# A change to a kernel

A Trainium2 kernel in raw Bass. Each change is traced through the code before it is run; then its result is given, and at the end why.

## The inputs

From the reference program:

~~~python
D_MODEL = 1024
BATCH = 1
SEQ = 512
DEPTH = 1
DEC_BATCH = 8
DEC_SEQ = 4
PAST_LEN = 4096
PAGE_SIZE = 128
RET_HEADS = 4
RET_QK_DIM = D_MODEL // 8
RET_V_DIM = D_MODEL // 4
RET_CHUNK = 128
RET_THETA = 10000.0
RET_QK = RET_HEADS * RET_QK_DIM
RET_V = RET_HEADS * RET_V_DIM
ATT_GROUPS = ((128, 1), (512, 4), (2048, 16))
N_GROUPS = 3
ATT_HEADS = 4
ATT_HEAD_DIM = 64
ROPE_DIM = ATT_HEAD_DIM // 4
ROPE_THETA = 500000.0
BAND_BLOCK = 128
ATT_W = N_GROUPS * ATT_HEADS * ATT_HEAD_DIM
ATT_OUT = ATT_HEADS * ATT_HEAD_DIM
D_FF = 2816
CONV_W = 3
EPS = 1e-6
IN_WIDTHS = (RET_QK, RET_QK, RET_V, RET_V, ATT_W, ATT_W, ATT_W, D_MODEL, D_MODEL)
D_IN = 2 * RET_QK + 2 * RET_V + 3 * ATT_W + 2 * D_MODEL
kernel_name = 'hybrid_retention_dilated_attn_convffn_step'
F32 = jnp.float32
_drawn_inputs = setup_inputs
def setup_inputs(seed: int = 0) -> dict:
    key = jax.random.key(seed)
    ks = jax.random.split(key, 24)
    nrm = jax.random.normal
    L = DEPTH
    def gain(k):
        return 1.0 + 0.02 * nrm(k, (L, D_MODEL), F32)
    def win_len(w):
        return min(w, PAST_LEN)
    return {
        'x_prompt': nrm(ks[0], (BATCH, SEQ, D_MODEL), F32),
        'x_sample': nrm(ks[1], (DEC_BATCH, DEC_SEQ, D_MODEL), F32),
        'cache_kv_g0': nrm(ks[2], (L, DEC_BATCH, win_len(ATT_GROUPS[0][0]), 2, ATT_HEADS, ATT_HEAD_DIM), F32),
        'cache_kv_g1': nrm(ks[3], (L, DEC_BATCH, win_len(ATT_GROUPS[1][0]), 2, ATT_HEADS, ATT_HEAD_DIM), F32),
        'cache_kv_g2': nrm(ks[4], (L, DEC_BATCH, win_len(ATT_GROUPS[2][0]), 2, ATT_HEADS, ATT_HEAD_DIM), F32),
        'state_ret': 0.5 * nrm(ks[5], (L, DEC_BATCH, RET_HEADS, RET_QK_DIM, RET_V_DIM), F32),
        'state_conv': nrm(ks[6], (L, DEC_BATCH, CONV_W - 1, 2 * D_FF), F32),
        'norm_mix_pre': gain(ks[7]),
        'w_in': nrm(ks[8], (L, D_MODEL, D_IN), F32) * D_MODEL ** -0.5,
        'w_branch_ret': nrm(ks[9], (L, RET_V, D_MODEL), F32) * RET_V ** -0.5,
        'w_branch_attn': nrm(ks[10], (L, ATT_OUT, D_MODEL), F32) * ATT_OUT ** -0.5,
        'w_out': nrm(ks[11], (L, D_MODEL, D_MODEL), F32) * D_MODEL ** -0.5,
        'norm_mix_post': gain(ks[12]),
        'norm_ffn_pre': gain(ks[13]),
        'w_ffn_up': nrm(ks[14], (L, D_MODEL, 2 * D_FF), F32) * D_MODEL ** -0.5,
        'conv_w': nrm(ks[15], (L, CONV_W, 2 * D_FF), F32) * CONV_W ** -0.5,
        'conv_b': 0.02 * nrm(ks[16], (L, 2 * D_FF), F32),
        'w_ffn_down': nrm(ks[17], (L, D_FF, D_MODEL), F32) * D_FF ** -0.5,
        'norm_ffn_post': gain(ks[18]),
    }
def setup_inputs(seed=0):
    import zlib
    import numpy as np
    out = dict(_drawn_inputs(seed))
    spreads = {}
    factors = {'norm_mix_post': 3.51, 'norm_ffn_pre': 2.754, 'conv_b': 3.427, 'norm_ffn_post': 5.004}
    for name, (base, spread) in spreads.items():
        noise = np.random.default_rng([zlib.crc32(name.encode()), seed]).standard_normal(out[name].shape)
        drawn = base * np.exp(spread * noise) if base else spread * noise
        out[name] = __import__('jax').numpy.asarray(drawn.astype(out[name].dtype))
    for name, factor in factors.items():
        out[name] = (out[name] * factor).astype(out[name].dtype)
    return out
~~~

## The kernel

This version passes the check below. Parts that the changes do not touch are left out, as marked.

~~~python
import math
from contextlib import ExitStack
import numpy as np
import concourse.bass as bass
from concourse import mybir
D = 1024
KT = D // 128
SEQ = 512
NB = 8
DT = 4
TS = NB * DT
NTOK = SEQ + TS
HALF = NTOK // 2
TILES = 5
PAST = 4096
RH, DK, DV, CHUNK = 4, 128, 256, 128
GROUPS = ((128, 1), (512, 4), (2048, 16))
NG, AH, HD = 3, 4, 64
DFF = 2816
FT = DFF // 128
EPS = 1e-6
SLOT = 1024
NEG = -1e30
S_RET, S_ATT, S_RG, S_GB, S_GA, S_BA = 0, 16, 34, 42, 58, 66
S_OUT = S_BA + 2
S_UP = S_OUT + 8
S_DN = S_UP + 2 * FT
NSLOT = S_DN + FT
BA_W = 256
BLOCKS = ([(S_RET + 4 * n, 4, 2, 512) for n in range(4)] + [(S_ATT + 4 * n, 4, 2, 512) for n in range(4)]
          + [(S_ATT + 16, 2, 4, 256)] + [(S_RG + 4 * n, 4, 2, 512) for n in range(2)]
# ... lines 32 to 37 stand in the diff
    return slice(128 * i, 128 * i + rows(i))
# ... lines 39 to 44 stand in the diff
    order = []
    for i in range(TILES):
        for half in range(2):
            order.append((("x", i, half), 5 + (2 * i + half) % 3))
    turned = lambda b: [(("t", b, i), 5 + i % 3) for i in range(TILES)]
# ... lines 50 to 61 left out
    for st in range(17):
        if st:
            order += [(("pt", st - 1, j), 4 + j) for j in range(turns(st - 1))]
            if st % 2 == 0:
                order.append((("o", st // 2 - 1), 7))
# ... lines 67 to 75 stand in the diff
        out[key] = (bank, seen.get(bank, 0))
        seen[bank] = seen.get(bank, 0) + 1
    return out
USES = psum_uses()
# ... lines 80 to 86 left out
    out, at = {}, 0
# ... lines 88 to 144 left out
def build_layer(nc, a, o):
    F, R = mybir.dt.float32, mybir.dt.float32r
# ... lines 147 to 149 left out
    def sb(name, at, shape, dt=F):
        return nc.alloc_sbuf_tensor_at(name, shape, dt, offset=base + 4 * at)
    T1h = sb("T1h", 0, [128, KT, NTOK], R)
    T1l = sb("T1l", 4352, [128, KT, NTOK], R)
    T1s = sb("T1s", 8704, [128, KT, TS])
    wraw = sb("wraw", 9216, [128, 2, SLOT])
    whi = sb("whi", 11264, [128, 2, SLOT], R)
    wlo = sb("wlo", 13312, [128, 2, SLOT], R)
# ... lines 158 to 168 left out
    ss_n, rt_n, rs_n = (col(90 + 15 * k, 15) for k in range(3))
    eps = col(135, 1)
    ss_h = col(136, 5)
    assert CR_N <= 2304
    X = (STAT + 144 + 7) // 8 * 8
    ATT = X + 17168
    SCR = ATT + 10368
    END = (229368 - base) // 4
# ... lines 177 to 190 left out
    avs = sb("av_s", ATT + 9600, [128, 768])
    xin = sb("xin", ATT, [128, TILES, D])
    gpre = sb("gpre", ATT + 5120, [128, D])
    xn = sb("xn", ATT + 6144, [128, 2, D])
    junk = sb("junk", ATT + 8192, [128, D])
    at = SCR
    tmp_s = sb("tmp_s", at, [128, 512]); at += 512
# ... lines 198 to 214 left out
    at = SCR
# ... lines 216 to 218 left out
    aoh = sb("aoh", at, [128, 2, NTOK], R); at += 2 * NTOK
    aol = sb("aol", at, [128, 2, NTOK], R); at += 2 * NTOK
# ... lines 221 to 227 left out
    sga = sb("sga", X, [128, KT, NTOK])
    kvv = (sb("kvv0", ATT + 6528, [128, 3, DT, 256]), sb("kvv1", X + 4352, [128, 3, DT, 256]),
           sb("kvv2", V0 + 4352, [128, 3, DT, 256]))
    srow = sb("srow", X + 7808, [128, NG, 160])
    at = SCR
    pad0 = sb("pad0", at, [128, 256]); at += 256
    pad1 = sb("pad1", at, [128, 2, 1024]); at += 2048
    pnew = sb("pnew", at, [128, NG, 128]); at += 384
# ... lines 236 to 240 left out
    MT = ATT
    mTh = sb("mTh", MT, [128, KT, NTOK], R)
    mTl = sb("mTl", MT + 4352, [128, KT, NTOK], R)
    mTs = sb("mTs", MT + 8704, [128, KT, TS])
    mtmp = sb("mtmp", SCR, [128, 3, NTOK])
    xo = sb("xo", X, [128, TILES, D])
    xr = sb("xr", X + 5120, [128, TILES, D])
    gpost = sb("gpost", X + 10240, [128, D])
    gffn = sb("gffn", X + 11264, [128, D])
# ... lines 250 to 255 stand in the diff
    U0 = X + 30464
    UW = 2 + SEQ + NB * 6
    CW = UW - 2
    ub = sb("u", U0, [128, 2, 2, UW])
# ... lines 260 to 263 left out
    fo = sb("fo", 0, [128, TILES, D])
# ... lines 265 to 277 left out
    P = [ctx.enter_context(nc.psum_tensor(f"bank{n}", [128, 512], F)) for n in range(8)]
    def sem(name):
        return ctx.enter_context(nc.semaphore(name))
    w_raw = [sem(f"w_raw{n}") for n in range(2)]
    w_hi, w_lo, w_used, w_seen = sem("w_hi"), sem("w_lo"), sem("w_used"), sem("w_seen")
    b_full = sem("b_full")
    b_free = [sem(f"b_free{i}") for i in range(TILES)]
    a_free = [sem(f"a_free{n}") for n in range(2)]
    bank_full = {n: sem(f"bank_full{n}") for n in range(4, 8)}
    bank_free = {n: sem(f"bank_free{n}") for n in range(4, 8)}
    split_hi = sem("split_hi")
    x_in = [sem(f"x_in{i}") for i in range(TILES)]
    x_again = [sem(f"x_again{i}") for i in range(TILES)]
# ... lines 291 to 309 left out
    kv_in = [sem(f"kv_in{n}") for n in range(9)]
    q_in = [sem(f"q_in{n}") for n in range(3)]
    s_step, pads_ready, qbd_ready, v_used, s_probs = (sem("s_step"), sem("pads_ready"), sem("qbd_ready"),
# ... lines 313 to 318 stand in the diff
    conv_done, tail_done, head_ready, conv_tap = sem("conv_done"), sem("tail_done"), sem("head_ready"), sem("conv_tap")
    gelu_done, f_done, f_hi, f_lo = sem("gelu_done"), sem("f_done"), sem("f_hi"), sem("f_lo")
    half_sq, half_bias, x_scaled = sem("half_sq"), sem("half_bias"), sem("x_scaled")
# ... lines 322 to 325 left out
    def emptied(eng, key):
        bank, n = USES[key]
        eng.wait_ge(bank_free[bank], n + 1)
    def filled(eng, key):
# ... lines 330 to 335 stand in the diff
    qs_dram = nc.dram_tensor("sample_queries", [TS, 768], F).ap()
    new_kv_dram = nc.dram_tensor("sample_keys_values", [TS, 2, 768], F).ap()
    up_loop = 2 * FT // 4
# ... lines 339 to 394 left out
    def _(pool):
# ... lines 396 to 501 left out
        for g in range(NG):
            for hp in range(2):
                for par in range(2):
                    dst = qbd[64 * par:64 * par + 64, g, hp, :].rearrange("p (n h) -> p n h", h=4)[:, :, 2 * hp + par]
                    last = nc.gpsimd.tensor_copy(dst, aqT[64 * par:64 * par + 64, 2 * g + hp, SEQ:NTOK])
        last.then_inc(qbd_ready, 1)
# ... lines 508 to 514 stand in the diff
                pool.wait_ge(s_step, 48)
                pool.wait_ge(a_free[1], 8)
            place = kvv[n % 9 // 3][:, n % 3]
            if g == 0:
                pool.dma_start(place[:, 0, :], kv_dram[0][0, b, :, 1].rearrange("n h d -> n (h d)")
                               ).then_inc(kv_in[n % 9], 16)
            else:
                src = kv_dram[g][0, b].rearrange("(n r) c h d -> n r c (h d)", r=GROUPS[g][1])[:, 0:DT, 1]
                pool.dma_start(place, src).then_inc(kv_in[n % 9], 16)
# ... lines 524 to 526 left out
        nc.gpsimd.memset(pad0[:], 0.0).then_inc(pads_ready, 1)
        nc.gpsimd.memset(pad1[:], 0.0).then_inc(pads_ready, 1)
# ... lines 529 to 535 stand in the diff
            r = rows(i)
            pool.dma_start(xr[0:r, i, :], a["x_prompt"][0, 128 * i:128 * i + 128, :] if i < 4 else
# ... lines 538 to 550 stand in the diff
        pool.sem_inc(tail_done, 4)
        with pool.Fori(0, up_loop) as it:
            for q in range(2):
                for j in range(2):
                    tile = it * 2 + (q + FT * j)
                    u_s = ub[:, q, j, 2 + SEQ:].rearrange("p (b t) -> p b t", t=6)
# ... lines 557 to 580 left out
    def _(act):
        steps = [0]
        def step(ins):
            steps[0] += 1
            ins.then_inc(act_step, 1)
# ... lines 586 to 599 stand in the diff
        def tile_end(bi, i):
            if i == 3:
# ... lines 602 to 621 stand in the diff
                for w, scale in scales:
                    ins = nc.scalar.activation(dst(i)[:, at_:at_ + w], P[i][:, at_:at_ + w], ACT.Copy, scale=scale)
                    at_ += w
                ins.then_inc(b_free[i], 1)
# ... lines 626 to 643 left out
        def half_squares(first_bi, x, junk_, base):
            for i in range(TILES):
                r = rows(i)
                if base + i:
                    act.wait_ge(half_sq, base + i)
                act.wait_ge(b_free[i], first_bi + 1)
                nc.scalar.activation(junk_[0:r, 0:512], x[0:r, i, 0:512], ACT.Square, accum_out=ss_h[0:r, i:i + 1]
                                     ).then_inc(half_sq, 1)
# ... lines 652 to 658 stand in the diff
                    tile_end(bi, i)
                    src = P[i][:, :]
                else:
                    act.wait_ge(b_free[4], bi + 1)
                    src = x[0:r, 4, 512:1024]
                nc.scalar.activation(junk_[0:r, 0:512], src, ACT.Square, accum_out=ss_n[0:r, at_ + i:at_ + i + 1]
                                     ).then_inc(squared, 1)
                act.wait_ge(squared, i + 1)
                nc.scalar.activation(rt_n[0:r, at_ + i:at_ + i + 1], ss_n[0:r, at_ + i:at_ + i + 1], ACT.Sqrt, scale=1.0 / D,
                                     bias=ss_h[0:r, i:i + 1]).then_inc(rooted, 1)
# ... lines 669 to 694 left out
        sample_dst = {
            BLK_RQ: RBq[0:TS, 4, :], BLK_RK: RBk[0:TS, 4, :], BLK_RV: vs[0:TS, 0:512], BLK_RV + 1: vs[0:TS, 512:1024],
            BLK_AQ: RBq[0:TS, 4, :], BLK_AQK: RBq[0:TS, 4, :], BLK_AK: RBq[0:TS, 4, :],
            BLK_AV: avs[0:TS, 0:512], BLK_AV2: avs[0:TS, 512:768],
        }
# ... lines 700 to 720 left out
        for bi in range(BLK_RG):
# ... lines 722 to 748 left out
        for g in range(2):
            bi = BLK_RG + g
            first, n = BLOCKS[bi][:2]
            for s in range(n - 1):
                w_split(first + s + 2)
                if g == 1 and s == 2:
                    for i in range(TILES):
                        split_evac(("r", 0, i), rTh, None, 0, i)
# ... lines 757 to 763 stand in the diff
                    dst, src = etmp[0:TS, 0, :], tmp_s[0:TS, :]
                else:
                    tile_end(bi, j - 1)
                    dst, src = etmp[:, j % 2, :], P[j - 1][:, :]
# ... lines 768 to 834 left out
        for n in range(KT):
# ... lines 836 to 839 left out
            nc.scalar.activation(sga[:, n, HALF:NTOK], P[2 * p + 1][:, 0:HALF], ACT.Tanh, scale=0.5).then_inc(a_free[p], 1)
            if n in (0, 1, 6):
                {0: sample_exp, 1: sample_turned, 6: sample_attended}[n]()
        def mix_high(n):
            act.wait_ge(mix_sum, n + 1)
# ... lines 845 to 893 stand in the diff
        def gelu(at, n):
            act.wait_ge(conv_done, at * 2 + (2 * n + 5))
# ... lines 896 to 921 left out
        first, n = BLOCKS[BLK_DN][:2]
        for s in range(2 * n):
            if s == n - 1:
                evac_block(BLK_DN, lambda i: fo[:, i, 0:512], fo[0:TS, 4, 0:512], ((512, 1.0),))
            if s == n:
# ... lines 927 to 933 stand in the diff
    @block.tensor
    def _(pe):
        mm = nc.tensor.matmul
        def open_bank(key):
            bank, n = USES[key]
            if n:
                pe.wait_ge(bank_free[bank], n)
            return P[bank], bank_full[bank]
        def turn(key, srcs, n, m=128):
            b, full = open_bank(key)
            for k, src in enumerate(srcs):
                last = nc.tensor.transpose(b[0:m, k * n:(k + 1) * n], src, ident[0:n, 0:n])
            last.then_inc(full, 1)
        def b_block(bi, Th, Tl, Ts, between=None, ready=None, operand=None, tail=1):
# ... lines 948 to 1015 left out
        def a_tile(slot, Th, Tl, kt, banks, mid=None, w0=0):
            first = None
            for half in range(2):
                if half and mid:
                    mid()
                dst = P[banks + half][:, 0:HALF]
                c = slice(HALF * half, HALF * half + HALF)
                for k in range(kt):
                    cut = slice(w0 + 128 * k, w0 + 128 * k + 128)
                    Wh, Wl = whi[:, slot % 2, cut], wlo[:, slot % 2, cut]
                    one = mm(dst, Wh, Th[:, k, c], start=k == 0, stop=False)
                    if first is None:
                        first = one
                        if w0 == 0:
                            first.then_inc(w_seen, 1)
                    mm(dst, Wh, Tl[:, k, c], start=False, stop=False)
# ... lines 1032 to 1044 stand in the diff
            for i in range(TILES):
                pe.wait_ge(rope_done, 5 * ROPE_BLOCKS.index(bi) + i + 1)
                turn(("t", bi, i), [src[0:rows(i), i, 128 * k:128 * k + 128] for k in range(4)], rows(i))
# ... lines 1048 to 1118 left out
        for bi in range(BLK_RG):
# ... lines 1120 to 1205 left out
        def sample_scores():
# ... lines 1207 to 1212 left out
                    last = mm(b[:, 32 * g:32 * g + 32], qbd[:, g, hp, :], akT[:, 2 * g + hp, SEQ:NTOK], start=hp == 0, stop=hp == 1)
            last.then_inc(full, 1)
        def sample_turn():
# ... lines 1216 to 1247 stand in the diff
            a_tile(S_GA + n, T1h, T1l, KT, 2 * (n % 2)).then_inc(w_used, 1)
            if n == 0:
                sample_scores()
# ... lines 1251 to 1293 stand in the diff
        tile = lambda t: t[:].rearrange("p (k n) -> p k n", k=FT)
        fh, fl, fs = tile(fTh), tile(fTl), tile(fTs)
# ... lines 1296 to 1307 left out
    def _(dve):
        v = nc.vector
        steps = [0]
        def step(ins):
            steps[0] += 1
            ins.then_inc(dve_step, 1)
# ... lines 1314 to 1328 stand in the diff
        rope_tiles = [0]
        def rope(bi):
            buf = RBk if bi == BLK_RK else RBq
            for i in range(TILES):
                r = rows(i)
                dve.wait_ge(b_free[i], bi + 1)
# ... lines 1335 to 1337 left out
                if bi in (BLK_RQ, BLK_RK):
# ... lines 1339 to 1344 left out
                    for side in range(2):
                        last = v.tensor_tensor(tn[:, :, side, :], x[:, :, 1 - side, :],
# ... lines 1347 to 1415 left out
        for bi in range(BLK_RG):
# ... lines 1417 to 1489 left out
        def gated(n, gate, src, out, frees):
            for half in range(2):
                c = slice(HALF * half, HALF * half + HALF)
                last = v.scalar_tensor_tensor(out[:, c], gate[:, c], 1.0, P[src + half][:, 0:HALF], ALU.add, ALU.mult)
            last.then_inc(frees, 1)
# ... lines 1495 to 1564 left out
        def mix_low(n):
            p = n % 3
# ... lines 1567 to 1586 stand in the diff
            v.tensor_scalar(ss_h[:, 0:4], ss_h[:, 0:4], 1.0 / D, EPS, ALU.mult, ALU.add)
            v.tensor_scalar(ss_h[0:TS, 4:5], ss_h[0:TS, 4:5], 1.0 / D, EPS, ALU.mult, ALU.add).then_inc(half_bias, 1)
        def scaled(out, x, i, at_, gain, signal):
            r = rows(i)
            rs = rs_n[0:r, at_ + i:at_ + i + 1]
            step(v.reciprocal(rs, rt_n[0:r, at_ + i:at_ + i + 1]))
            src = P[i][:, :] if i < 4 else x[0:r, 4, 512:1024]
            ins = v.scalar_tensor_tensor(out[0:r, 512:1024], src, rs, gain[0:r, 512:1024], ALU.mult, ALU.mult)
            if i < 4:
# ... lines 1596 to 1628 stand in the diff
        dve.sem_inc(f_lo, 1)
        with dve.Fori(0, up_loop) as it:
            for q in range(2):
                for j in range(2):
                    t1 = 2 * q + j + 1
                    dve.wait_ge(w_hi, it * 4 + (S_UP + t1 + 2))
# ... lines 1635 to 1666 left out
        first, n = BLOCKS[BLK_DN][:2]
# ... lines 1668 to 1732 left out
~~~

## The check

Each version is built for the chip and then run in the instruction-level simulator with its race detector on. The run must end, and the outputs must be finite and agree with the reference within bounds. A version can fail by a data race, a semaphore race, a deadlock, NaN or inf, wrong values, a read of memory that it has not written, or a refusal by the build. The simulator fills memory that was never written with NaN and refuses most reads of bytes that still belong to an earlier tile.

## Change 1, to the kernel above

~~~diff
--- before.py
+++ after.py
@@ -32,6 +32,10 @@
           + [(S_OUT + 4 * n, 4, 2, 512) for n in range(2)] + [(S_DN + 11 * n, 11, 2, 512) for n in range(2)])
 BLK_RQ, BLK_RK, BLK_RV, BLK_AQ, BLK_AQK, BLK_AK, BLK_AV, BLK_AV2, BLK_RG, BLK_OUT, BLK_DN = 0, 1, 2, 4, 5, 6, 7, 8, 9, 11, 13
 ROPE_BLOCKS = (BLK_RQ, BLK_RK, BLK_AQ, BLK_AQK, BLK_AK)
+NORM_ORDER = (0, 4, 1, 2, 3)
+ROOTS = {key: n + 1 for n, key in enumerate((("m", 0), ("m", 1), ("h", 0), ("m", 2), ("h", 1), ("h", 2), ("m", 3), ("h", 3), ("m", 4), ("h", 4)))}
+HEAD_COLS = {0: slice(0, 128), 1: slice(128, 256), 4: slice(256, 288), 2: slice(288, 416), 3: slice(416, 544)}
+UP_HALVES = ((0, 288), (288, 256))
 def rows(i):
     return 128 if i < 4 else TS
 def cols(i):
@@ -39,6 +43,9 @@
 def attention_blocks(qb):
     return ([(1, kb) for kb in range(qb + 1)] + [(2, kb) for kb in range(qb + 1)]
             + [(0, kb) for kb in range(max(qb - 1, 0), qb + 1)])
+def value_piece(n):
+    e, g, q = n // 12, n % 12 // 4, n % 4
+    return 2 * q + e, g
 def turns(s):
     return -(-len(attention_blocks(s // 4)) // 4)
 def psum_uses():
@@ -67,9 +74,11 @@
         if st < 15:
             order += [(("s", st + 1, g), 4 + g) for g in range(NG)]
     order += [(("st",), 4), (("sn",), 5), (("sp",), 6), (("spn",), 4), (("sv",), 7), (("so",), 5)]
-    for i in range(TILES):
+    order += [(("ba", n, half), 5 + (2 * n + half) % 3) for n in range(KT) for half in range(2)]
+    order.append((("os",), 5))
+    for p, i in enumerate(NORM_ORDER):
         for half in range(2):
-            order.append((("h2", i, half), 5 + (2 * i + half) % 3))
+            order.append((("h2", i, half), 5 + (2 * p + half) % 3))
     order += [(("cv", j), 5 + j % 3) for j in range(2 * FT // 4)]
     seen, out = {}, {}
     for key, bank in order:
@@ -250,6 +259,12 @@
     tmpn = sb("tmpn", SCR + 1200, [128, 2, D])
     hn = sb("hn", SCR + 3248, [128, 2, D])
     njunk = sb("njunk", SCR + 5296, [128, D])
+    out_split = [sb(f"out_split{n}", 2 * SLOT * n, [128, 2, SLOT], R) for n in range(4)]
+    apart_hi = {S_OUT + 4: sb("apart_hi0", ATT + 9216, [128, SLOT], R), S_OUT + 6: sb("apart_hi1", X + 12288, [128, SLOT], R),
+                S_OUT + 7: sb("apart_hi2", X + 13312, [128, SLOT], R)}
+    apart_lo = {S_OUT + 4: sb("apart_lo0", SCR + 6912, [128, SLOT], R), S_OUT + 6: sb("apart_lo1", X + 14336, [128, SLOT], R),
+                S_OUT + 7: sb("apart_lo2", X + 15360, [128, SLOT], R)}
+    assert SCR + 6912 + SLOT <= END and ATT + 9216 + SLOT <= SCR
     fTh = sb("fTh", X + 5120, [128, FT * NTOK], R)
     fTl = sb("fTl", X + 17088, [128, FT * NTOK], R)
     fTs = sb("fTs", X + 29056, [128, FT * TS])
@@ -313,6 +328,7 @@
                                                      sem("v_used"), sem("s_probs"))
     s_max, s_exp, o_row, os_hi, os_lo = (sem(n) for n in ("s_max", "s_exp", "o_row", "os_hi", "os_lo"))
     branch_done = sem("branch_done")
+    m_gated = sem("m_gated")
     mix_sum, mix_hi, mix_lo = sem("mix_sum"), sem("mix_hi"), sem("mix_lo")
     n_sq, n_rt, x2_ready, h_ready = sem("n_sq"), sem("n_rt"), sem("x2_ready"), sem("h_ready")
     u_evac = [sem(f"u_evac{n}") for n in range(2)]
@@ -330,6 +346,12 @@
         bank, n = USES[key]
         eng.wait_ge(bank_full[bank], n + 1)
         return P[bank]
+    def w_halves(s):
+        if S_OUT <= s < S_OUT + 4:
+            return out_split[s - S_OUT][:, 0, :], out_split[s - S_OUT][:, 1, :]
+        if s in apart_hi:
+            return apart_hi[s][:], apart_lo[s][:]
+        return whi[:, s % 2, :], wlo[:, s % 2, :]
     def c_sample(c):
         return c[:, 2 + SEQ:UW].rearrange("p (b t) -> p b t", t=6)[:, :, 0:4]
     w_dram, kv_dram = a["weights"], [a[f"cache_kv_g{g}"] for g in range(NG)]
@@ -508,7 +530,7 @@
         pool.wait_ge(av_out, 16 * (NG + 1))
         pool.wait_ge(w_used, S_GA)
         def load_values(n):
-            b, g = n // NG, n % NG
+            b, g = value_piece(n)
             if n >= 9:
                 pool.wait_ge(v_used, n - 8)
             elif n == 6:
@@ -529,7 +551,7 @@
         for n in range(6, 24):
             load_values(n)
         for n in range(KT):
-            pool.wait_ge(a_free[n % 2], 13 + n // 2)
+            pool.wait_ge(m_gated, n + 1)
             nc.gpsimd.tensor_tensor(mtmp[:, n % 3, :], mtmp[:, n % 3, :], mixr[:, n, :], ALU.add).then_inc(mix_sum, 1)
         pool.wait_ge(mix_lo, KT)
         for i in range(TILES):
@@ -538,13 +560,8 @@
                            a["x_sample"].rearrange("b t d -> (b t) d")).then_inc(x_again[i], 16)
         pool.dma_start(gpost[:], a["norm_mix_post"].broadcast_to([128, D])).then_inc(g2_in, 16)
         pool.dma_start(gffn[:], a["norm_ffn_pre"].broadcast_to([128, D])).then_inc(g2_in, 16)
-        for i in range(TILES):
-            r = rows(i)
-            pool.wait_ge(x_again[i], 16)
-            pool.wait_ge(x_scaled, i + 1)
-            nc.gpsimd.tensor_tensor(xo[0:r, i, :], tmpn[0:r, i % 2, :], xr[0:r, i, :], ALU.add).then_inc(x2_ready, 1)
-        filled(pool, ("h2", 4, 1))
-        emptied(pool, ("h2", 4, 1))
+        filled(pool, ("h2", NORM_ORDER[-1], 1))
+        emptied(pool, ("h2", NORM_ORDER[-1], 1))
         pool.dma_start(cvs[:], a["conv_state"]).then_inc(cvs_in, 16)
         step(nc.gpsimd.memset(ub[:], 0.0))
         pool.wait_ge(cvs_in, 16)
@@ -586,14 +603,21 @@
             act.wait_ge(act_step, steps[0])
         def w_split(s):
             act.wait_ge(w_raw[s % 2], 16 * (s // 2 + 1))
-            if s >= 2:
+            if S_OUT <= s <= S_OUT + 4:
+                act.wait_ge(w_used, S_BA)
+            elif s in (S_OUT + 5, S_UP):
+                act.wait_ge(w_used, S_BA + (1 if s == S_UP else 2))
+            elif s in (S_OUT + 6, S_OUT + 7):
+                act.wait_ge(mix_sum, KT)
+            elif s >= 2:
                 act.wait_ge(w_used, s - 1)
-            nc.scalar.activation(whi[:, s % 2, :], wraw[:, s % 2, :], ACT.Copy).then_inc(w_hi, 1)
+            nc.scalar.activation(w_halves(s)[0], wraw[:, s % 2, :], ACT.Copy).then_inc(w_hi, 1)
         def split_evac(key, Th, Ts, k0, i):
             b = filled(act, key)
             n = rows(i)
             src = b[:, 0:4 * n].rearrange("p (k n) -> p k n", k=4)
-            ins = nc.scalar.activation(Th[:, k0:k0 + 4, cols(i)], src, ACT.Copy)
+            c = cols(i) if key[0] != "h2" else HEAD_COLS[i]
+            ins = nc.scalar.activation(Th[:, k0:k0 + 4, c], src, ACT.Copy)
             if i == 4 and Ts is not None:
                 ins = nc.scalar.activation(Ts[:, k0:k0 + 4, :], src, ACT.Copy)
             ins.then_inc(split_hi, 1)
@@ -602,20 +626,20 @@
                 act.wait_ge(w_used, sum(BLOCKS[bi][:2]))
             else:
                 act.wait_ge(b_full, 4 * bi + (2, 3, 4, 0, 1)[i])
-        def sample_rows(bi, dst, scales):
-            quarter = BLOCKS[bi][3] // 4
+        def sample_rows(b, width, dst, scales):
+            quarter = width // 4
             ends, at_ = [], 0
             for w, scale in scales:
                 at_ += w
                 ends.append((at_, scale))
             for j in range(4):
                 scale = next(s for end, s in ends if quarter * (j + 1) <= end)
-                ins = nc.scalar.activation(dst[:, quarter * j:quarter * j + quarter], P[4][32 * j:32 * j + TS, 0:quarter],
+                ins = nc.scalar.activation(dst[:, quarter * j:quarter * j + quarter], b[32 * j:32 * j + TS, 0:quarter],
                                            ACT.Copy, scale=scale)
-            ins.then_inc(b_free[4], 1)
+            return ins
         def evac_block(bi, dst, sample_dst, scales):
             tile_end(bi, 4)
-            sample_rows(bi, sample_dst, scales)
+            sample_rows(P[4], BLOCKS[bi][3], sample_dst, scales).then_inc(b_free[4], 1)
             for i in range(4):
                 tile_end(bi, i)
                 at_ = 0
@@ -652,7 +676,7 @@
             act.wait_ge(half_sq, base + TILES)
             step(nc.scalar.activation(junk_[:, 0:1], eps[:, 0:1], ACT.Sqrt))
         def roots(bi, x, junk_, at_, squared, rooted):
-            act.wait_ge(half_bias, (bi - BLK_OUT) // 2 + 1)
+            act.wait_ge(half_bias, TILES + 1)
             for i in range(TILES):
                 r = rows(i)
                 if i < 4:
@@ -757,7 +781,7 @@
             tile_end(bi, 4)
             if g:
                 act.wait_ge(r_ready, 5)
-            sample_rows(bi, tmp_s[0:TS, :], ((512, 1.0),))
+            sample_rows(P[4], 512, tmp_s[0:TS, :], ((512, 1.0),)).then_inc(b_free[4], 1)
             for j in range(TILES):
                 if j == 0:
                     act.wait_ge(b_free[4], bi + 1)
@@ -845,49 +869,83 @@
             nc.scalar.activation(mTh[:, n, :], mtmp[:, n % 3, :], ACT.Copy, scale=0.5)
             nc.scalar.activation(mTs[:, n, :], mtmp[:, n % 3, SEQ:NTOK], ACT.Copy, scale=0.5).then_inc(mix_hi, 1)
         for n in range(KT):
-            if n == 4:
-                w_split(S_OUT)
+            if n in (1, 3, 5, 7):
+                w_split(S_OUT + n // 2)
             if n:
                 mix_high(n - 1)
-        w_split(S_OUT + 1)
         mix_high(KT - 1)
-        first, n = BLOCKS[BLK_OUT][:2]
-        for s in range(2 * n):
-            if s == n - 1:
-                evac_block(BLK_OUT, lambda i: xo[:, i, 0:512], xo[0:TS, 4, 0:512], ((512, 1.0),))
-            if s == n:
-                half_squares(BLK_OUT, xo, njunk, 0)
-            if s == 2 * n - 1:
-                tile_end(BLK_OUT + 1, 4)
-                sample_rows(BLK_OUT + 1, xo[0:TS, 4, 512:1024], ((512, 1.0),))
-            if s < 2 * n - 1:
-                w_split(first + s + 2)
-        roots(BLK_OUT + 1, xo, njunk, 0, n_sq, n_rt)
+        def out_evac(i):
+            tile_end(BLK_OUT, i)
+            nc.scalar.activation(xo[:, i, 0:512], P[i][:, :], ACT.Copy).then_inc(b_free[i], 1)
+        w_split(S_OUT + 4)
+        tile_end(BLK_OUT, 4)
+        sample_rows(P[4], 512, xo[0:TS, 4, 0:512], ((512, 1.0),)).then_inc(b_free[4], 1)
+        w_split(S_OUT + 5)
+        out_evac(0)
+        out_evac(1)
+        w_split(S_OUT + 6)
+        out_evac(2)
+        out_evac(3)
+        w_split(S_OUT + 7)
         for j in range(2):
             act.sem_inc(u_evac[j], 1)
-        for i in range(TILES + 1):
-            if i < TILES:
-                r = rows(i)
-                act.wait_ge(x2_ready, i + 1)
-                nc.scalar.activation(njunk[0:r], xo[0:r, i, :], ACT.Square, accum_out=ss_n[0:r, 5 + i:6 + i]).then_inc(n_sq, 1)
-                act.wait_ge(n_sq, TILES + i + 1)
-                nc.scalar.activation(rt_n[0:r, 5 + i:6 + i], ss_n[0:r, 5 + i:6 + i], ACT.Sqrt, scale=1.0 / D,
-                                     bias=eps[0:r, 0:1]).then_inc(n_rt, 1)
-            if i:
-                for half in range(2):
-                    split_evac(("h2", i - 1, half), T1h, None, 4 * half, i - 1)
-            if i == TILES - 1:
-                w_split(S_UP + 1)
+        def mixed_root(p):
+            i = NORM_ORDER[p]
+            r = rows(i)
+            act.wait_ge(b_free[i], BLK_OUT + 1)
+            nc.scalar.activation(njunk[0:r, 0:512], xo[0:r, i, 0:512], ACT.Square, accum_out=ss_h[0:r, i:i + 1]
+                                 ).then_inc(half_sq, 1)
+            if i < 4:
+                tile_end(BLK_OUT + 1, i)
+                src = P[i][:, :]
+            else:
+                b = filled(act, ("os",))
+                sample_rows(b, 512, xo[0:TS, 4, 512:1024], ((512, 1.0),)).then_inc(b_free[4], 1)
+                act.wait_ge(b_free[4], BLK_OUT + 2)
+                act.sem_inc(bank_free[5], 1)
+                src = xo[0:r, 4, 512:1024]
+            nc.scalar.activation(njunk[0:r, 512:1024], src, ACT.Square, accum_out=ss_n[0:r, i:i + 1]).then_inc(n_sq, 1)
+            act.wait_ge(n_sq, ROOTS["m", p])
+            act.wait_ge(half_bias, p + 1)
+            nc.scalar.activation(rt_n[0:r, i:i + 1], ss_n[0:r, i:i + 1], ACT.Sqrt, scale=1.0 / D, bias=ss_h[0:r, i:i + 1]
+                                 ).then_inc(n_rt, 1)
+        def hidden_root(p):
+            i = NORM_ORDER[p]
+            r = rows(i)
+            act.wait_ge(x2_ready, p + 1)
+            nc.scalar.activation(njunk[0:r], xo[0:r, i, :], ACT.Square, accum_out=ss_n[0:r, 5 + i:6 + i]).then_inc(n_sq, 1)
+            act.wait_ge(n_sq, ROOTS["h", p])
+            nc.scalar.activation(rt_n[0:r, 5 + i:6 + i], ss_n[0:r, 5 + i:6 + i], ACT.Sqrt, scale=1.0 / D, bias=eps[0:r, 0:1]
+                                 ).then_inc(n_rt, 1)
+        def hidden_hi(p):
+            for half in range(2):
+                split_evac(("h2", NORM_ORDER[p], half), T1h, None, 4 * half, NORM_ORDER[p])
+        mixed_root(0)
+        mixed_root(1)
+        hidden_root(0)
+        mixed_root(2)
+        hidden_root(1)
+        hidden_hi(0)
+        w_split(S_UP)
+        hidden_root(2)
+        mixed_root(3)
+        hidden_hi(1)
+        hidden_root(3)
+        hidden_hi(2)
+        mixed_root(4)
+        w_split(S_UP + 1)
+        hidden_root(4)
+        hidden_hi(3)
+        hidden_hi(4)
         def columns(at, n, j):
             q, t1 = n % 2, 2 * n + j + 1
             act.wait_ge(w_used, at * 2 + (S_UP + t1))
             act.wait_ge(conv_done, at * 2 + t1)
             act.wait_ge(tail_done, at * 2 + t1)
-            nc.scalar.activation(ub[:, q, j, 2:2 + HALF], P[2 * j][:, 0:HALF], ACT.Copy)
-            nc.scalar.activation(ub[:, q, j, 2 + HALF:2 + SEQ], P[2 * j + 1][:, 0:SEQ - HALF], ACT.Copy)
             u_s = ub[:, q, j, 2 + SEQ:].rearrange("p (b t) -> p b t", t=6)
-            nc.scalar.activation(u_s[:, :, 2:6], P[2 * j + 1][:, SEQ - HALF:HALF].rearrange("p (b t) -> p b t", t=4),
-                                 ACT.Copy).then_inc(u_evac[j], 1)
+            nc.scalar.activation(ub[:, q, j, 2:258], P[2 * j][:, 0:256], ACT.Copy)
+            nc.scalar.activation(u_s[:, :, 2:6], P[2 * j][:, 256:288].rearrange("p (b t) -> p b t", t=4), ACT.Copy)
+            nc.scalar.activation(ub[:, q, j, 258:2 + SEQ], P[2 * j + 1][:, 0:256], ACT.Copy).then_inc(u_evac[j], 1)
         def up_split(at, n, j):
             act.wait_ge(w_raw[j], at * 16 + 16 * ((S_UP + 2 * n + 2 + j) // 2 + 1))
             nc.scalar.activation(whi[:, j, :], wraw[:, j, :], ACT.Copy).then_inc(w_hi, 1)
@@ -927,7 +985,7 @@
                 half_squares(BLK_DN, fo, fjunk, TILES)
             if s == 2 * n - 1:
                 tile_end(BLK_DN + 1, 4)
-                sample_rows(BLK_DN + 1, fo[0:TS, 4, 512:1024], ((512, 1.0),))
+                sample_rows(P[4], 512, fo[0:TS, 4, 512:1024], ((512, 1.0),)).then_inc(b_free[4], 1)
             if first + s + 2 < NSLOT:
                 w_split(first + s + 2)
         roots(BLK_DN + 1, fo, fjunk, 10, y_sq, y_rt)
@@ -1032,13 +1090,13 @@
                     last = mm(dst, Wl, Th[:, k, c], start=False, stop=k == kt - 1)
             return last
         pe.wait_ge(ident_in, 16)
-        def turn_wide(key, src, i):
+        def turn_wide(key, src, i, par):
             for half in range(2):
-                turn((key, i, half), [src[0:rows(i), i % 2, 128 * k:128 * k + 128] for k in range(4 * half, 4 * half + 4)],
+                turn((key, i, half), [src[0:rows(i), par, 128 * k:128 * k + 128] for k in range(4 * half, 4 * half + 4)],
                      rows(i))
         def turn_input(i):
             pe.wait_ge(x_norm, i + 1)
-            turn_wide("x", xn, i)
+            turn_wide("x", xn, i, i % 2)
         T1 = (lambda k, c: T1h[:, k, c], lambda k, c: T1l[:, k, c], lambda k: T1s[:, k, :])
         def turn_block(bi):
             src = RBk if bi == BLK_RK else RBq
@@ -1216,32 +1274,34 @@
             pe.wait_ge(s_probs, 1)
             turn(("sp",), [srow[:, g, 0:128] for g in range(NG)], 128)
             turn(("spn",), [srow[:, g, 128:160] for g in range(NG)], 128, 32)
-        def sample_values(batches):
-            if 0 in batches:
+        def sample_values(e, g):
+            if e == 0 and g == 0:
                 emptied(pe, ("sp",))
                 emptied(pe, ("spn",))
                 open_bank(("sv",))
             b, full = P[7], bank_full[7]
-            for bb in batches:
-                q = bb // 2
-                dst = b[32 * q:32 * q + 32, 0:256]
-                for g in range(NG):
-                    n = NG * bb + g
-                    pe.wait_ge(kv_in[n % 9], 16 * (n // 9 + 1))
-                    place = kvv[n % 9 // 3][:, n % 3]
-                    if g == 0:
-                        last = mm(dst, pad0[:, 32 * bb:32 * bb + 32], place[:, 0, :], start=bb % 2 == 0, stop=False)
+            first = 12 * e + 4 * g
+            rows_of = lambda q: b[32 * q:32 * q + 32, 0:256]
+            place = lambda n: kvv[n % 9 // 3][:, n % 3]
+            for q in range(4):
+                n = first + q
+                pe.wait_ge(kv_in[n % 9], 16 * (n // 9 + 1))
+            for t in range(DT if g else 1):
+                for q in range(4):
+                    bb, n = 2 * q + e, first + q
+                    if g:
+                        at_ = 32 * (4 * bb + t)
+                        last = mm(rows_of(q), pad1[:, g - 1, at_:at_ + 32], place(n)[:, t, :], start=False, stop=False)
                     else:
-                        for t in range(DT):
-                            last = mm(dst, pad1[:, g - 1, 32 * (4 * bb + t):32 * (4 * bb + t) + 32], place[:, t, :],
-                                      start=False, stop=False)
-                    last.then_inc(v_used, 1)
-                if bb % 2 == 1:
-                    for g in range(NG):
-                        last = mm(dst, pnew[0:TS, g, 32 * q:32 * q + 32], avs[0:TS, 256 * g:256 * g + 256], start=False,
-                                  stop=g == 2)
-                if bb == NB - 1:
-                    last.then_inc(full, 1)
+                        last = mm(rows_of(q), pad0[:, 32 * bb:32 * bb + 32], place(n)[:, 0, :], start=e == 0, stop=False)
+                    if t == (DT - 1 if g else 0):
+                        last.then_inc(v_used, 1)
+            if e == 1 and g == NG - 1:
+                for gg in range(NG):
+                    for q in range(4):
+                        last = mm(rows_of(q), pnew[0:TS, gg, 32 * q:32 * q + 32], avs[0:TS, 256 * gg:256 * gg + 256],
+                                  start=False, stop=gg == 2)
+                last.then_inc(full, 1)
         for n in range(KT):
             pe.wait_ge(w_lo, S_GA + n + 1)
             pe.wait_ge(a_free[n % 2], 8 + n // 2)
@@ -1251,43 +1311,158 @@
             elif n == 1:
                 sample_turn()
             elif n < 6:
-                sample_values(((0,), (1, 2), (3, 4, 5), (6, 7))[n - 2])
+                for e, g in (((0, 0), (0, 1)), ((0, 2), (1, 0)), ((1, 1),), ((1, 2),))[n - 2]:
+                    sample_values(e, g)
             elif n == 6:
                 pe.wait_ge(o_row, 1)
                 turn(("so",), [orow[:, :]], 128, HD)
+        def branch(n):
+            slot, w0 = S_BA + n // 4, BA_W * (n % 4)
+            pe.wait_ge(w_lo, slot + 1)
+            for half in range(2):
+                b, full = open_bank(("ba", n, half))
+                dst = b[:, 0:HALF]
+                c = slice(HALF * half, HALF * half + HALF)
+                for k in range(2):
+                    cut = slice(w0 + 128 * k, w0 + 128 * k + 128)
+                    Wh, Wl = whi[:, slot % 2, cut], wlo[:, slot % 2, cut]
+                    one = mm(dst, Wh, aoh[:, k, c], start=k == 0, stop=False)
+                    if n % 4 == half == k == 0:
+                        one.then_inc(w_seen, 1)
+                    mm(dst, Wh, aol[:, k, c], start=False, stop=False)
+                    last = mm(dst, Wl, aoh[:, k, c], start=False, stop=k == 1)
+                last.then_inc(full, 1)
+        def branch_slot_done(n):
+            emptied(pe, ("ba", n, 1))
+            pe.sem_inc(w_used, 1)
+        def out_sample(bi, s, b):
+            first, n, per, w = BLOCKS[bi]
+            slot, quarter = first + s, w // 4
+            pe.wait_ge(w_raw[slot % 2], 16 * (slot // 2 + 1))
+            for kk in range(per):
+                k = s * per + kk
+                for j in range(4):
+                    at_ = kk * w + quarter * j
+                    last = mm(b[32 * j:32 * j + TS, 0:quarter], mTs[:, k, :], wraw[:, slot % 2, at_:at_ + quarter],
+                              start=k == 0, stop=k == n * per - 1)
+            return last
+        def out_tile(bi, i, s, seen=False, full=False):
+            first, n, per, w = BLOCKS[bi]
+            hi, lo = w_halves(first + s)
+            for kk in range(per):
+                k = s * per + kk
+                Wh, Wl = hi[:, kk * w:(kk + 1) * w], lo[:, kk * w:(kk + 1) * w]
+                one = mm(P[i][:, 0:w], mTh[:, k, cols(i)], Wh, start=k == 0, stop=False)
+                if seen and kk == 0:
+                    one.then_inc(w_seen, 1)
+                if full and kk == 0:
+                    one.then_inc(b_full, 1)
+                mm(P[i][:, 0:w], mTh[:, k, cols(i)], Wl, start=False, stop=False)
+                last = mm(P[i][:, 0:w], mTl[:, k, cols(i)], Wh, start=False, stop=k == n * per - 1)
+            return last
+        def second_sample(s):
+            b, full = P[5], bank_full[5]
+            if s == 0:
+                open_bank(("os",))
+            last = out_sample(BLK_OUT + 1, s, b)
+            last.then_inc(full if s == 3 else w_seen, 1)
+        def out_step(s):
+            pe.wait_ge(mix_lo, 2 * s + 2)
+            last = out_sample(BLK_OUT, s, P[4])
+            last.then_inc(b_full if s == 3 else w_seen, 1)
+            pe.wait_ge(w_lo, S_OUT + s + 1)
+            for i in range(4):
+                if s == 3 and i in (1, 3):
+                    second_sample(i // 2)
+                last = out_tile(BLK_OUT, i, s, seen=s == 3 and i == 0)
+                if s == 3:
+                    if i < 3:
+                        last.then_inc(b_full, 1)
+                    else:
+                        last.then_inc(w_used, 4)
         pe.wait_ge(os_lo, 1)
-        for n in range(KT):
-            pe.wait_ge(w_lo, S_BA + n // 4 + 1)
-            pe.wait_ge(a_free[n % 2], 12 + n // 2)
-            a_tile(S_BA + n // 4, aoh, aol, 2, 2 * (n % 2), w0=BA_W * (n % 4)
-                   ).then_inc(w_used if n % 4 == 3 else branch_done, 1)
-        pe.wait_ge(a_free[0], 16)
-        pe.wait_ge(a_free[1], 16)
-        for nb in range(2):
-            b_block(BLK_OUT + nb, lambda k, c: mTh[:, k, c], lambda k, c: mTl[:, k, c], lambda k: mTs[:, k, :],
-                    operand=None if nb else lambda k: pe.wait_ge(mix_lo, k + 1))
-        def turn_hidden(i):
-            pe.wait_ge(h_ready, i + 1)
-            turn_wide("h2", hn, i)
-        for i in range(TILES):
-            turn_hidden(i)
-        def rest_ready():
-            for i in (3, 4):
-                for half in range(2):
-                    emptied(pe, ("h2", i, half))
-        for i in range(TILES):
-            pe.wait_ge(b_free[i], BLK_OUT + 2)
-        for i in range(3):
+        for n in range(6):
+            branch(n)
+            if n == 4:
+                branch_slot_done(3)
+        pe.wait_ge(a_free[0], 12)
+        pe.wait_ge(a_free[1], 12)
+        for i in range(5):
+            pe.wait_ge(b_free[i], BLK_OUT)
+        out_step(0)
+        branch(6)
+        branch(7)
+        out_step(1)
+        branch_slot_done(7)
+        out_step(2)
+        out_step(3)
+        def turn_hidden(p):
+            pe.wait_ge(h_ready, p + 1)
+            turn_wide("h2", hn, NORM_ORDER[p], p % 2)
+        def out_rows(p, turned):
+            i = NORM_ORDER[p]
+            pe.wait_ge(b_free[i], BLK_OUT + 1)
+            for s in range(4):
+                if p == 0:
+                    pe.wait_ge(w_lo, S_OUT + 4 + s + 1)
+                if s in turned:
+                    turn_hidden(turned[s])
+                last = out_tile(BLK_OUT + 1, i, s, full=p == s == 0, seen=p == 2 and s == 0)
+            if i == 3:
+                last.then_inc(w_used, 4)
+            else:
+                last.then_inc(b_full, 1)
+        out_rows(0, {})
+        second_sample(2)
+        second_sample(3)
+        out_rows(2, {})
+        out_rows(3, {2: 0})
+        out_rows(4, {1: 1, 3: 2})
+        def up_half(j, half):
+            at_, width = UP_HALVES[half]
+            dst = P[2 * j + half][:, 0:width]
+            c = slice(at_, at_ + width)
+            for k in range(KT):
+                cut = slice(128 * k, 128 * k + 128)
+                Wh, Wl = whi[:, j, cut], wlo[:, j, cut]
+                one = mm(dst, Wh, T1h[:, k, c], start=k == 0, stop=False)
+                if k == half == 0:
+                    one.then_inc(w_seen, 1)
+                mm(dst, Wh, T1l[:, k, c], start=False, stop=False)
+                last = mm(dst, Wl, T1h[:, k, c], start=False, stop=k == KT - 1)
+            return last
+        def head_ready_for(p):
             for half in range(2):
-                emptied(pe, ("h2", i, half))
-        def up_round(it):
+                emptied(pe, ("h2", NORM_ORDER[p], half))
+        head_ready_for(2)
+        head_ready_for(1)
+        pe.wait_ge(b_free[0], BLK_OUT + 2)
+        pe.wait_ge(b_free[2], BLK_OUT + 2)
+        pe.wait_ge(w_lo, S_UP + 1)
+        pe.wait_ge(u_evac[0], 1)
+        pe.wait_ge(u_evac[1], 1)
+        up_half(0, 0)
+        turn_hidden(TILES - 2)
+        pe.wait_ge(w_lo, S_UP + 2)
+        up_half(1, 0)
+        turn_hidden(TILES - 1)
+        pe.wait_ge(b_free[1], BLK_OUT + 2)
+        pe.wait_ge(b_free[3], BLK_OUT + 2)
+        pe.wait_ge(b_free[4], BLK_OUT + 2)
+        head_ready_for(TILES - 2)
+        head_ready_for(TILES - 1)
+        up_half(0, 1).then_inc(w_used, 1)
+        up_half(1, 1).then_inc(w_used, 1)
+        def up_pair(at, n):
+            for j in range(2):
+                pe.wait_ge(w_lo, at * 2 + (S_UP + 2 * n + j + 1))
+                pe.wait_ge(u_evac[j], at + (n + 1))
+                up_half(j, 0)
+                up_half(j, 1).then_inc(w_used, 1)
+        up_pair(0, 1)
+        with pe.Fori(0, up_loop - 1) as it:
             for q in range(2):
-                for j in range(2):
-                    pe.wait_ge(w_lo, it * 4 + (S_UP + 2 * q + j + 1))
-                    pe.wait_ge(u_evac[j], it * 2 + (q + 1))
-                    a_tile(j, T1h, T1l, KT, 2 * j, rest_ready if q == j == 0 else None).then_inc(w_used, 1)
-        with pe.Fori(0, up_loop) as it:
-            up_round(it)
+                up_pair(it * 2, 2 + q)
         pe.wait_ge(u_evac[0], FT + 1)
         pe.wait_ge(u_evac[1], FT + 1)
         pe.wait_ge(tail_done, 2 * FT + 4)
@@ -1314,15 +1489,16 @@
             dve.wait_ge(dve_step, steps[0])
         def w_split(s):
             dve.wait_ge(w_hi, s + 1)
-            v.tensor_tensor(wlo[:, s % 2, :], wraw[:, s % 2, :], whi[:, s % 2, :].bitcast(F), ALU.subtract
-                            ).then_inc(w_lo, 1)
+            hi, lo = w_halves(s)
+            v.tensor_tensor(lo, wraw[:, s % 2, :], hi.bitcast(F), ALU.subtract).then_inc(w_lo, 1)
         def split_evac(key, Th, Tl, k0, i):
             b = filled(dve, key)
             n = rows(i)
             dve.wait_ge(split_hi, SPLIT_NO[key] + 1)
             src = b[:, 0:4 * n].rearrange("p (k n) -> p k n", k=4)
-            hi = Th[:, k0:k0 + 4, cols(i)].bitcast(F)
-            v.tensor_tensor(Tl[:, k0:k0 + 4, cols(i)], src, hi, ALU.subtract).then_inc(bank_free[USES[key][0]], 1)
+            c = cols(i) if key[0] != "h2" else HEAD_COLS[i]
+            hi = Th[:, k0:k0 + 4, c].bitcast(F)
+            v.tensor_tensor(Tl[:, k0:k0 + 4, c], src, hi, ALU.subtract).then_inc(bank_free[USES[key][0]], 1)
         def norm_scale(out, x, root, rs, gain):
             step(v.reciprocal(rs, root))
             return v.scalar_tensor_tensor(out, x, rs, gain, ALU.mult, ALU.mult)
@@ -1567,20 +1743,23 @@
             dve.wait_ge(mix_hi, n + 1)
             v.scalar_tensor_tensor(mTl[:, n, :], mtmp[:, p, :], 0.5, mTh[:, n, :].bitcast(F), ALU.mult, ALU.subtract
                                    ).then_inc(mix_lo, 1)
-        for n in range(KT):
-            if n % 4 == 3:
-                dve.wait_ge(w_used, S_BA + n // 4 + 1)
-            else:
-                dve.wait_ge(branch_done, n - n // 4 + 1)
-            p = n % 2
+        def branch_gated(n):
             if n >= 3:
                 dve.wait_ge(mix_lo, n - 2)
-            gated(n, sga[:, n, :], 2 * p, mtmp[:, n % 3, :], a_free[p])
-            if n == 4:
-                w_split(S_OUT)
+            for half in range(2):
+                key = ("ba", n, half)
+                b = filled(dve, key)
+                c = slice(HALF * half, HALF * half + HALF)
+                v.scalar_tensor_tensor(mtmp[:, n % 3, c], sga[:, n, c], 1.0, b[:, 0:HALF], ALU.add, ALU.mult
+                                       ).then_inc(bank_free[USES[key][0]], 1)
+            dve.wait_ge(bank_free[USES[("ba", n, 1)][0]], USES[("ba", n, 1)][1] + 1)
+            dve.sem_inc(m_gated, 1)
+        for n in range(KT):
+            branch_gated(n)
+            if n in (1, 3, 5, 7):
+                w_split(S_OUT + n // 2)
             if n:
                 mix_low(n - 1)
-        w_split(S_OUT + 1)
         mix_low(KT - 1)
         def half_means(count):
             dve.wait_ge(half_sq, count)
@@ -1596,33 +1775,46 @@
                 ins.then_inc(b_free[i], 1)
             v.scalar_tensor_tensor(out[0:r, 0:512], x[0:r, i, 0:512], rs, gain[0:r, 0:512], ALU.mult, ALU.mult
                                    ).then_inc(signal, 1)
-        first, n = BLOCKS[BLK_OUT][:2]
-        for s in range(2 * n):
-            if s == 2 * n - 1:
-                half_means(TILES)
-            else:
-                w_split(first + s + 2)
+        for s in range(S_OUT + 4, S_UP):
+            w_split(s)
         dve.wait_ge(g2_in, 32)
-        def mixed(i):
-            dve.wait_ge(n_rt, i + 1)
-            if i >= 2:
-                dve.wait_ge(x2_ready, i - 1)
-            scaled(tmpn[:, i % 2, :], xo, i, 0, gpost, x_scaled)
-        def hidden(i):
+        def mixed(p):
+            i = NORM_ORDER[p]
             r = rows(i)
-            dve.wait_ge(n_rt, TILES + i + 1)
-            if i >= 2:
-                filled(dve, ("h2", i - 2, 1))
-            norm_scale(hn[0:r, i % 2, :], xo[0:r, i, :], rt_n[0:r, 5 + i:6 + i], rs_n[0:r, 5 + i:6 + i], gffn[0:r]
+            dve.wait_ge(half_sq, p + 1)
+            v.tensor_scalar(ss_h[0:r, i:i + 1], ss_h[0:r, i:i + 1], 1.0 / D, EPS, ALU.mult, ALU.add).then_inc(half_bias, 1)
+            dve.wait_ge(n_rt, ROOTS["m", p])
+            scaled(tmpn[:, p % 2, :], xo, i, 0, gpost, x_scaled)
+            dve.wait_ge(x_again[i], 16)
+            dve.wait_ge(x_scaled, p + 1)
+            v.tensor_tensor(xo[0:r, i, :], tmpn[0:r, p % 2, :], xr[0:r, i, :], ALU.add).then_inc(x2_ready, 1)
+        def hidden(p):
+            i = NORM_ORDER[p]
+            r = rows(i)
+            dve.wait_ge(n_rt, ROOTS["h", p])
+            if p >= 2:
+                filled(dve, ("h2", NORM_ORDER[p - 2], 1))
+            norm_scale(hn[0:r, p % 2, :], xo[0:r, i, :], rt_n[0:r, 5 + i:6 + i], rs_n[0:r, 5 + i:6 + i], gffn[0:r]
                        ).then_inc(h_ready, 1)
-        def hidden_lo(i):
+        def hidden_lo(p):
             for half in range(2):
-                split_evac(("h2", i, half), T1h, T1l, 4 * half, i)
-        for stage, i in ((mixed, 0), (mixed, 1), (hidden, 0), (mixed, 2), (hidden, 1), (hidden_lo, 0), (mixed, 3),
-                         (hidden, 2), (hidden_lo, 1), (mixed, 4), (hidden, 3), (hidden_lo, 2), (hidden, 4),
-                         (hidden_lo, 3)):
-            stage(i)
+                split_evac(("h2", NORM_ORDER[p], half), T1h, T1l, 4 * half, NORM_ORDER[p])
+        mixed(0)
+        mixed(1)
+        hidden(0)
+        mixed(2)
+        hidden(1)
+        hidden_lo(0)
+        w_split(S_UP)
+        hidden(2)
+        mixed(3)
+        hidden_lo(1)
+        hidden(3)
+        hidden_lo(2)
+        mixed(4)
         w_split(S_UP + 1)
+        hidden(4)
+        hidden_lo(3)
         hidden_lo(4)
         dve.wait_ge(convp_in, 16)
         dve.sem_inc(conv_done, 4)
~~~

### Trace

1. Hunks in order.
- Constants: `NORM_ORDER`, `ROOTS`, `HEAD_COLS`, `UP_HALVES`, `value_piece`.
- `psum_uses`: 16 "ba" uses and one "os" use, banks 5 to 7; "h2" by position.
- SBUF: `out_split` at 0..8192, three `apart_hi`/`apart_lo` pairs; `m_gated`; `w_halves`.
- Pool: value loads reordered, `m_gated` wait, residual adds removed.
- ACT: `w_split` waits, `sample_rows` arguments, interleaved root chain, `columns` split 256/32/256.
- PE: `sample_values`, `branch`, `out_step`, `out_rows`, `up_half`, loop of `up_loop - 1`.
- DVE: `w_halves`, `branch_gated`, `mixed` with the add, `hidden`, `hidden_lo`.

2. Slots: S_BA=66, S_OUT=68, S_UP=76. Does `out_split` overwrite live T1? It covers T1h and T1l up to 8192. The last reader is GA n=7, slot 65, whose increment brings `w_used` to 66. `act.wait_ge(w_used, S_BA)` covers slots 68 to 71, and DVE follows through `w_hi`. Later `hidden_hi(0)` writes T1h only after a transpose that PE issues behind every `out_step`. The Trainium skill states that matmuls complete in program order.

3. The other weight homes. Slot 73 uses whi[1], last read by slot 67, and waits for `w_used` 68. Slot 76 uses whi[0], last read by 66, and waits for 67. Slot 77 waits for 76, which `out_rows(4)` gives by `then_inc(w_used, 4)` on top of 72. `apart_hi0`, ATT+9216..10240, overlaps avs and the end of kvv0, both last read at GA n=5. mTs ends at ATT+8960. `apart_lo0`, SCR+6912..7936, lies beyond njunk, which ends at 6320. The pairs at X+12288..16384 lie past gffn and wait for `mix_sum` 8. The old tenants of that range are partly in left-out lines.

4. Value pieces: n = 12e+4g+q. GA n=2 takes 0..7, n=3 takes 8..15, n=4 takes 16..19, n=5 takes 20..23. Loads 9 onward wait for `v_used` n-8, and PE increments in n order. At n=9 that is 1, already given at GA 2. Are four open groups in bank 7 a problem? Each is in its own quadrant (32q), `start=e == 0` occurs once per quadrant, and pnew comes last. The Trainium skill says that groups in different quadrants are independent.

5. Branch phase. Banks for n=0: 5,6; n=3: 5,6; n=4: 7,5; n=7: 7,5. Could the weight chain stop? ACT at n=3 needs raw slot 69, presumably after `w_seen` for slot 67, from `branch(4)`. That opens bank 7 after gated(2) and bank 5 after gated(3), both ahead of DVE's `w_split(69)`. Slot 70 needs the sample matmul of `out_step(0)`, which waits for `mix_lo` 2, given at DVE n=2. Slot 71 needs `out_step(1)`, behind branches 6 and 7; (7,1) needs gated(6). `out_step(1)` waits for `mix_lo` 4, given at DVE n=4. No cycle.

6. `branch_slot_done` uses a sequencer increment, which is no completion signal by itself. It first waits for `emptied(pe, ("ba", n, 1))`, so the matmuls are finished: `w_used` goes to 67, then 68. `m_gated` likewise follows DVE's wait on its own bank_free. mtmp slot n%3 is reused after `mix_lo` n-2.

7. Do out blocks race with GA in banks 0..3? `a_free` 12 on both parities covers GA 6 and 7, and `b_free` 11 covers earlier blocks. In block 11 `b_full` goes 45 (sample), 46, 47, 48, matching `(2,3,4,0,1)`, and tile 3 gives `w_used` 72. In block 12 the first matmul of tile 0 supplies 49, then 50, 51, 52; tile 4 uses "os". BLK_DN starts from 52 as before.

8. "os" in bank 5 follows ("ba",7,1) through `open_bank`. ACT frees it by `sem_inc` after waiting for `b_free[4]` 13, so its reads are complete. DVE's earlier bank_free[5] increments were waited on by PE, and its next come after h2 opens. The waits are not ambiguous.

9. Does `w_seen` before the `w_lo` wait let raw data be overwritten? `last.then_inc(b_full if s==3 else w_seen, 1)` fires after PE's sample read, possibly before DVE's low half. The loader that fills wraw is in left-out lines, as is the body of `b_block`; whether it also waits for `w_lo` cannot be seen. Counts are one per slot: 71 at tile 0 of step 3, then 72, 73, 74, and 75 in `out_rows(2)`. This place stays open.

10. Root chain. ACT order is m0,m1,h0,m2,h1,h2,m3,h3,m4,h4, equal to `ROOTS`. njunk writes are separated by n_sq and half_bias waits. `half_bias` reaches 5, so `TILES + 1` fits the single later increment. DVE's add waits for `x_scaled` p+1 and `x_again`; xo readers on ACT were ordered through n_rt. tmpn reuse at p=2 follows n_rt h0, itself behind `x2_ready` 1.

11. Deadlock test at the tightest place, `out_rows(4)`: turn_hidden(2) opens banks 6 and 7; bank 7 needs hidden_lo(1), behind DVE mixed(3), behind ACT mixed_root(3), which needs tile 2 from `out_rows(3)`, already issued. hidden(2) precedes mixed(3) and needs root h2 with `x2_ready` 3. mixed_root(4) needs `w_used` 76, after turn 2, and hidden_hi(2) precedes it. Turn 3 (banks 5,6) needs p1 and p2 freed; turn 4's bank 5 needs hidden_lo(3), which needs turn 3. It drains.

12. SPLIT_NO is in left-out lines. ACT and DVE both follow `NORM_ORDER`, as does USES; if the table derives from USES it agrees, but that is not shown.

13. Up projection. Columns 0..287 hold tiles 0,1,4, and `head_ready_for(2)` and `(1)` imply p0 by bank order. Bank 0 waits for `b_free[0]` and bank 2 for `b_free[2]`, both 13; banks 1 and 3 wait later, with p3 and p4 ready. `columns` reads 256 prompt, 32 sample and 256 prompt columns, matching the layout. Pairs: 0, 1, then 10 trips of 2, making 22. Trip 0 waits for `u_evac` 3 and the last pair for 22. `w_lo` reaches S_UP+44. The zeroing of ub waits for h2 position 4 emptied, after the last hn read.

14. No printed line fails. The riskiest new access is `out_split` over T1, closed by `act.wait_ge(w_used, S_BA)`. What remains is the unseen loader's treatment of `w_seen`, unseen tenants of the new weight homes, and SPLIT_NO; a data race would be the likeliest fault there. The forecast is a pass.

Verdict before the run: it passes the check (chance of passing: 75 in 100).

### Result

The version passed the check. It also gave the right result on a Trainium2 chip.

## Why change 1 passed

A near version failed with a data race:

~~~text
RaceCondition: Single-core race (core 0)
WRITE(wraw_52) without proper synchronization with prior op READ(wraw_52) which is PE instruction #3437, but this WRITE is only synchronized with PE instructions through #3436. The current op is SDMA packets on HWDGE queue of SP (qSPDynamicHW) engines 0,1,2,3,4,5,6,7,8,9,10,11,12,13,14,15 (#131 on engine 0).
Prior Instruction I-6323 :  PE Matmult wait:S[w_raw1]>=576 out=[dt.float32@bank4_set:[[512, 32], [1, 128]]] in=[dt.float32@wraw_52_set+1024:[[2048, 128], [1, 128]], dt.float32@mTs_114_set+192:[[256, 128], [1, 32]]] start_tensor_calc=False stop_tensor_calc=False tile_size=(128, 32) tile_position=(0, 0) 
[cut]
~~~

From that version to this one:

~~~diff
--- before.py
+++ after.py
@@ -1373,6 +1373,6 @@
             pe.wait_ge(w_lo, S_OUT + s + 1)
             for i in range(4):
-                if s == i == 3:
-                    second_sample(1)
+                if s == 3 and i in (1, 3):
+                    second_sample(i // 2)
                 last = out_tile(BLK_OUT, i, s, seen=s == 3 and i == 0)
                 if s == 3:
@@ -1396,5 +1396,4 @@
         branch_slot_done(7)
         out_step(2)
-        second_sample(0)
         out_step(3)
         def turn_hidden(p):
~~~

The order of `w_seen` increments is the delicate place. The counter records reads of `wraw` in slot order, and the count does not name its slot. In this version slot 71 is read by `out_sample` in `out_step(3)`, then `seen=s == 3 and i == 0` signals it. Only afterwards does `second_sample(i // 2)`, at `i in (1, 3)`, signal slots 72 and 73.

The near version called `second_sample(0)` before `out_step(3)`. Its `last.then_inc(full if s == 3 else w_seen, 1)` signalled slot 72 while slot 71 was still unread, so the reload of wraw[1], likely for slot 73, took that increment as slot 71's.

The message fits. `w_raw1>=576` is 16 * 36, hence slot 71. `wraw_52_set+1024` is the second raw half. `mTs_114_set+192` is k = 6, the first of step 3, and `bank4` is `P[4]`. The write was ordered only through PE #3436, likely the last matmul of `second_sample(0)`, while the reader is #3437. The SP loader's wait is left out, so its threshold is inferred. The rule, that a write must be ordered after the prior read, comes from the message.

The trace in hindsight. The forecast was right. Step 9 came nearest: it lists slots 71, 72, 73, 74, 75 in the order that matters, but asks about DVE's low half, not whether a later slot's increment can stand for an earlier read. It left the place open on the left-out loader and `b_block`, and step 14 named `out_split` over T1 as the riskiest access instead. Step 12 rested on the unseen `SPLIT_NO`, step 3 on unseen tenants of X+12288 to X+16384, and step 5 presumed the loader's `w_seen` wait. The pass settles these doubts for this version in the simulator, and the correct chip run is separate evidence.

To carry over. When matmuls that read different weight slots are interleaved and one counting semaphore frees the raw buffers, check that no later slot's increment comes before an earlier slot's read of the raw buffer.
